# A change to a kernel

A Trainium2 kernel in raw Bass. Each change is traced through the code before it is run; then its result is given, and at the end why.

## The inputs

From the reference program:

~~~python
D_MODEL = 1024
BATCH = 1
SEQ = 256
DEPTH = 2
GRID_W = 64
CTX_LEN = 256
RET_HEADS = 4
RET_DK = 128
RET_DV = 256
RET_CHUNK = 128
RET_GAMMA_EXP0 = 5
NA_HEADS = 8
NA_DH = 64
NA_KH_MAX = 8
NA_KW = 16
FOU_GROUPS = 4
FOU_DG = 128
N_BRANCH = 3
D_FF = 2816
ROPE_BASE = 10000.0
LN_EPS = 1e-6
RET_QK_W = RET_HEADS * RET_DK
RET_V_W = RET_HEADS * RET_DV
NA_W = NA_HEADS * NA_DH
FOU_W = FOU_GROUPS * FOU_DG
SPLIT_SIZES = (RET_QK_W, RET_QK_W, RET_V_W, RET_V_W, NA_W, NA_W, NA_W, FOU_W, N_BRANCH * D_MODEL)
SPLIT_POINTS = tuple(sum(SPLIT_SIZES[:i + 1]) for i in range(len(SPLIT_SIZES) - 1))
D_IN = sum(SPLIT_SIZES)
DEEPNORM_ALPHA = (2 * DEPTH) ** 0.25
DEEPNORM_BETA = (8 * DEPTH) ** -0.25
kernel_name = 'hybrid_retention_natten_fnet_prefix_trunk'
~~~

The reference program's inputs, by name, type and shape:

~~~text
x: float32 [1, 256, 1024]
c: float32 [1, 1024]
ctx: float32 [1, 256, 1024]
c_ctx: float32 [1024]
ada_w: float32 [2, 1024, 9216]
ada_b: float32 [2, 9216]
ln_w: float32 [2, 3, 1024]
ln_b: float32 [2, 3, 1024]
ffa_w1: float32 [2, 1024, 2816]
ffa_w3: float32 [2, 1024, 2816]
ffa_w2: float32 [2, 2816, 1024]
mix_w_in: float32 [2, 1024, 8192]
ret_decay_logit: float32 [2, 2, 4]
ret_gn_w: float32 [2, 1024]
ret_gn_b: float32 [2, 1024]
ret_w_out: float32 [2, 1024, 1024]
na_rpb: float32 [2, 8, 15, 31]
na_w_out: float32 [2, 512, 1024]
fou_w_out: float32 [2, 512, 1024]
mix_w_o: float32 [2, 1024, 1024]
ffb_w1: float32 [2, 1024, 2816]
ffb_w3: float32 [2, 1024, 2816]
ffb_w2: float32 [2, 2816, 1024]
~~~

## The kernel

This version passes the check below. Parts that the changes do not touch are left out, as marked.

~~~python
import itertools
from contextlib import ExitStack
import concourse.bass as bass
from concourse import mybir
F32 = mybir.dt.float32
F32R = mybir.dt.float32r
ALU = mybir.AluOpType
ACT = mybir.ActivationFunctionType
AXX = mybir.AxisListType.X
P = 128
D = 1024
KD = D // P
SEQ = CTX = 256
TOK = SEQ + CTX
NT = TOK // P
LT = SEQ // P
DEPTH = 2
FF = 2816
KF = FF // P
GRID_W = 64
ROWS = SEQ // GRID_W
RH, DK, DV = 4, 128, 256
NH, DH = 8, 64
FG = 4
RPB_R, RPB_C = 15, 31
TAB = 128
EPS = 1e-6
ALPHA = float((2 * DEPTH) ** 0.25)
C_RQ, C_RK, C_RV, C_RG = 0, 512, 1024, 2048
C_NQ, C_NK, C_NV, C_FU, C_GT = 3072, 3584, 4096, 4608, 5120
RING = 4
TAIL = RING
UN = 1024
FFN_IT = KF // 2
SUBS = 3 * DEPTH
AR = 2
FFN_ADA = (2, 1, 1, 2, 1, 1, 0) * 3 + (0,)
N_FIRST = 2 * KD
N_FFN = FFN_IT * 4
def plan():
    at, u = {}, 0
    def put(name, n):
        nonlocal u
        at[name] = u
        u += n
    put("first", N_FIRST)
    for l in range(DEPTH):
        put(("w13", 3 * l), N_FFN)
        put(("w2", 3 * l), KF)
        put(("ret_in", l), 4 * 4)
        put(("rv", l), 8)
        put(("fu", l), 4)
        put(("na_in", l), 2 * 4)
        put(("nv", l), 4)
        put(("merge", l), 8 * 5)
        put(("wo", l), 8)
        put(("w13", 3 * l + 2), N_FFN)
        put(("w2", 3 * l + 2), KF)
    at["end"] = u
    return at
def trunk(nc, io, out):
    AT = plan()
    END = AT["end"]
    ctx = ExitStack()
    with ctx:
        def sem(name):
            return ctx.enter_context(nc.semaphore(name))
        def sb(name, shape, dt=F32, scope=ctx):
            return scope.enter_context(nc.sbuf_tensor(name, shape, dt))
        ps = ctx.enter_context(nc.psum_tensor("ps", [P, 8, 512], F32))
# ... lines 71 to 83 left out
        c2 = sb("c2", [P, 2, KD])
# ... lines 85 to 93 left out
        raw = sb("raw", [P, RING, UN])
# ... lines 95 to 102 left out
        def transition(scope):
            return (sb("lnw" + scope.tag, [P, D], scope=scope), sb("lnb" + scope.tag, [P, D], scope=scope),
                    sb("tA" + scope.tag, [P, 2, D], scope=scope), sb("tB" + scope.tag, [P, NT, D], scope=scope))
# ... lines 106 to 151 left out
        tab = nc.dram_tensor("rpb_table", [DEPTH, NH, RPB_R, TAB], F32).ap()
        loaded = [sem(f"loaded{i}") for i in range(RING)]
        w_rounded, w_split, unit_done = sem("w_rounded"), sem("w_split"), sem("unit_done")
        c_in, ident_in, const_in, pad_zero, pad_in, tab_in, dist_in, dft_in, adab_in = [
            sem(n) for n in ("c_in", "ident_in", "const_in", "pad_zero", "pad_in", "tab_in", "dist_in", "dft_in", "adab_in")]
        x_in, tables_set, c_sig, c_silu = [sem(n) for n in ("x_in", "tables_set", "c_sig", "c_silu")]
        lg_abs, lg_exp, lg_ready = sem("lg_abs"), sem("lg_exp"), sem("lg_ready")
        ada_loaded = [sem(f"ada_loaded{i}") for i in range(AR)]
        ada_step, adab_turned, adab_copied, adab_ready = [sem(n) for n in ("ada_step", "adab_turned", "adab_copied", "adab_ready")]
        gbias_in, first_mm, ada_mm, gate_ready, mods_ready = [sem(n) for n in ("gbias_in", "first_mm", "ada_mm", "gate_ready", "mods_ready")]
# ... lines 162 to 181 left out
        def tiles(i):
            return NT if i < SUBS - 2 else LT
        def htiles(i):
            return NT if i < SUBS - 1 else LT
        def post0(i):
            return sum(tiles(j) for j in range(i))
        def pre0(i):
            return sum(htiles(j) for j in range(i))
        def y0(i):
            return sum(tiles(j) - 1 for j in range(i))
        def width(i):
            return tiles(i) * P
        def mid(l):
            return TOK if l < DEPTH - 1 else SEQ
        ffns = [i for i in range(SUBS) if i % 3 != 1]
        def ff0(i):
            return KF * ffns.index(i)
        def stage0(i):
            return sum(KF if j % 3 != 1 else KD for j in range(i))
        IN_A = 28
        r_items = [[(h, s) for h in range(RH) for s in range(2 if l < DEPTH - 1 else 1)] for l in range(DEPTH)]
        n_items = [[(h, s, q) for h in range(NH) for s in range(2 if l < DEPTH - 1 else 1) for q in range(LT)]
                   for l in range(DEPTH)]
        f_items = [[(gr, s) for gr in range(FG) for s in range(2 if l < DEPTH - 1 else 1)] for l in range(DEPTH)]
        r0 = [0, len(r_items[0])]
        n0 = [0, len(n_items[0])]
        f0 = [0, len(f_items[0])]
        N_CONST = 10
        SCORE_BANKS = (0, 1, 6)
        def streams(i):
            return 2 if tiles(i) == NT else 1
        def early(l):
            return 2 // (len(r_items[l]) // RH)
        def key_n(item):
            return TOK if item[1] == 0 else CTX
        def chunks(i):
            return [(i, 2)] + ([(i + 1, 0), (i + 1, 1)] if i + 1 < SUBS else [])
        def ada0(i):
            return KD * sum(len(chunks(j)) for j in range(i))
        def gate_halves(i):
            return 2 * sum(streams(j) for j in range(i))
        def chunk_streams(s, w):
            return streams(s) if w == 2 else htiles(s) // LT
        def ada_sums(i):
            return gate_halves(i) + 2 * i
        MERGE_ADA = KD + 2
        ada_ops = list(itertools.accumulate((chunk_streams(s, w) for i in range(SUBS) for s, w in chunks(i) for _ in range(KD)),
                                            initial=0))
        def load_bias(queue, l, h):
            for r in range(ROWS):
                row = (l * NH + h) * RPB_R + 7 - r
                src = bass.AP(tab.tensor, offset=row * TAB, ap=[[1, GRID_W], [TAB, ROWS], [1, GRID_W]])
                part = (r % 2) * GRID_W
                queue.dma_start(bias[part:part + GRID_W, h % 2, r // 2, :].rearrange("p (r c) -> p r c", r=ROWS), src)\
                     .then_inc(bias_in[h % 2], 16)
        block = ctx.enter_context(nc.Block())
        @block.sync
        def _(sp):
            def unit(u, src):
                if u >= N_FIRST + RING:
                    sp.wait_ge(w_split, u - RING + 1)
                elif u >= RING:
                    sp.wait_ge(unit_done, u - RING + 1)
                s = u % RING
                k = src.shape[1]
                sp.dma_start(raw[:, s, :].rearrange("p (k n) -> p k n", k=k), src).then_inc(loaded[s], 16)
            def ada_load(i, n):
                s, w = chunks(i)[n // KD]
                kt, m = n % KD, ada0(i) + n
                if m >= AR:
                    sp.wait_ge(ada_step, ada_ops[m - AR + 1])
                sp.dma_start(araw[:, m % AR, :], io["ada_w"][s // 3, kt * P:(kt + 1) * P, bass.ds((s % 3 * 3 + w) * D, D)])\
                  .then_inc(ada_loaded[m % AR], 16)
            def gate_bias(i):
                if i:
                    sp.wait_ge(gate_ready, gate_halves(i))
                c = (i % 3 * 3 + 2) * D
                sp.dma_start(gbias[:], io["ada_b"][i // 3, c:c + D].partition_broadcast(P)).then_inc(gbias_in, 16)
            def rows(w, c0, n, k0=0, k1=KD):
                return w[k0 * P:k1 * P, bass.ds(c0, n)].rearrange("(k p) n -> p k n", p=P)
            sp.dma_start(c2[:, 0, :], io["c"].rearrange("a (k p) -> p (a k)", p=P), allow_slow_non_contiguous=True).then_inc(c_in, 16)
            sp.dma_start(c2[:, 1, :], io["c_ctx"].rearrange("(k p) -> p k", p=P), allow_slow_non_contiguous=True).then_inc(c_in, 16)
            for u in range(N_FIRST):
                unit(u, rows(io["ada_w"][0], u * P, P))
            def ln_params(i, T):
                lnw, lnb = T[0], T[1]
                if i % 3 == 1:
                    sp.wait_ge(unit_done, AT["wo", i // 3])
                elif i >= 1:
                    sp.wait_ge(ff_mul, 2 + ff0(i) + 1)
                sp.dma_start(lnw[:], io["ln_w"][i // 3, i % 3].partition_broadcast(P)).then_inc(ln_in, 16)
                sp.dma_start(lnb[:], io["ln_b"][i // 3, i % 3].partition_broadcast(P)).then_inc(ln_in, 16)
            def ffn(i):
                l, w = i // 3, "ffa" if i % 3 == 0 else "ffb"
                w1, w3, w2 = io[w + "_w1"][l], io[w + "_w3"][l], io[w + "_w2"][l]
                u = AT["w13", i]
                gate_bias(i)
                n_ada = KD * len(chunks(i))
                issued = 0
                for p in range(KF):
                    unit(u + 2 * p, rows(w1, p * P, P))
                    upto = min(n_ada, sum(FFN_ADA[:max(p - 4, 0)]) + AR)
                    for n in range(issued, upto):
                        ada_load(i, n)
                    issued = upto
                    unit(u + 2 * p + 1, rows(w3, p * P, P))
# ... lines 288 to 340 left out
            for t in range(LT):
                sp.wait_ge(x_ready, post0(SUBS - 1) + t + 1)
                sp.dma_start(out[0, t * P:(t + 1) * P, :], x[:, t, :]).then_inc(stored, 16)
            sp.wait_ge(stored, 16 * LT)
        @block.scalar
        def _(act):
            A = nc.scalar
            def rounded(u):
                if u >= END:
                    return
                s = u % RING
                act.wait_ge(loaded[s], 16 * (u // RING + 1))
                act.wait_ge(unit_done, u - RING + 1)
                A.activation(wh[:, s, :], raw[:, s, :], ACT.Copy).then_inc(w_rounded, 1)
            def norm(i, tB, u):
                def pre_scale(t):
                    act.wait_ge(pre_rstd, pre0(i) + t + 1)
                    A.activation(tB[:, t], x[:, t], ACT.Identity, scale=mv[:, 1, t, 2:3],
                                 bias=mv[:, 1, t, 3:4]).then_inc(pre_norm, 1)
                def modulate(t):
                    act.wait_ge(h_turned, pre0(i) + t + 1)
                    y = ps[:, 2 * t:2 * t + 2].rearrange("p a n -> p (a n)").rearrange("p (k n) -> p k n", k=KD)
                    s = t // LT
                    for k in range(KD):
                        ins = A.activation(tB[:, t, k * P:(k + 1) * P], y[:, k], ACT.Identity, scale=modT[:, i % 2, 1, k, s:s + 1],
                                           bias=modT[:, i % 2, 0, k, s:s + 1])
                    ins.then_inc(h_mod, 1)
                def round_h(t):
                    if t < NT - 1:
                        act.wait_ge(h_mod, (NT - 1) * i + t + 1)
                    else:
                        act.wait_ge(h_mod_last, i + 1)
                    A.activation(hh[:, :, t * P:(t + 1) * P], tB[:, t].rearrange("p (k n) -> p k n", k=KD),
                                 ACT.Copy).then_inc(h_hi, 1)
                n = htiles(i)
                if i == 0:
                    for t in range(n):
                        pre_scale(t)
                    for j in range(RING):
                        rounded(N_FIRST + j)
                else:
                    for t in range(LT):
                        pre_scale(t)
                        for j in range(2):
                            rounded(u + 2 * t + j)
                act.wait_ge(mods_ready, 2 * (i + 1))
                for t in range(LT):
                    modulate(t)
                    round_h(t)
                if i > 0:
                    for t in range(LT, n):
                        pre_scale(t)
                for t in range(LT, n):
                    if t < NT - 1:
                        modulate(t)
                    round_h(t)
            def form_b(i, u, src, n, ready, base, per):
                N = width(i)
                sh_ = (stage_m if i % 3 == 1 else stage_f)[0]
                for k0 in range(n):
                    if k0 >= TAIL:
                        rounded(u + RING + k0 - TAIL)
                    act.wait_ge(ready, base + per * (k0 + 1))
                    if k0 >= TAIL:
                        act.wait_ge(unit_done, u + k0 - TAIL + 1)
                    A.activation(sh_[:, k0 % TAIL, 0:N], src[:, k0, 0:N], ACT.Copy).then_inc(stage_hi, 1)
            def ffn(i):
                N = htiles(i) * P
                u, m = AT["w13", i], ff0(i)
                for p in range(KF):
                    v, j = u + 2 * p, p % 2
                    rounded(v + 4)
                    act.wait_ge(unit_done, v + 1)
                    act.wait_ge(ff_mul, m + p + 1)
                    A.activation(T_ffn[2][:, j, 0:N], ps[:, 2 * j, 0:N], ACT.Sigmoid).then_inc(ff_sig, 1)
                    rounded(v + 5)
                form_b(i, AT["w2", i], g, KF, ff_mul, 2 + m, 1)
            def decay(l, h):
                f, b = 2 * l * RH + h, (2 * l + 1) * RH + h
                act.wait_ge(dec_arg, RH * l + h + 1)
                if RH * l + h >= 1:
                    act.wait_ge(dec_ready, RH * l + h)
                A.activation(dec[:, h % 2, 0:2], dec[:, h % 2, 0:2], ACT.Exp)
                A.activation(dec2[:], dist[:, 2], ACT.Exp, scale=small[:, 5, f:f + 1])
                A.activation(dec[:, h % 2, 2:4], dist[:, 3], ACT.Exp, scale=small[:, 5, b:b + 1]).then_inc(dec_exp, 1)
            def retention(l):
                items, b = r_items[l], r0[l]
                per = len(items) // RH
                for h in range(1, early(l)):
                    decay(l, h)
                for t in range(len(items)):
                    act.wait_ge(r_out, b + t + 1)
                    if t >= 1:
                        act.wait_ge(r_var, b + t)
                    A.activation(rq2[:], ps[:, 4 + t % 3].rearrange("p (a n) -> p a n", a=2), ACT.Square).then_inc(r_sq, 1)
                    if t + 2 < len(items) and (t + 2) % per == 0 and (t + 2) // per >= early(l):
                        decay(l, (t + 2) // per)
# ... lines 438 to 461 left out
            def mixer(l):
                i, N = 3 * l + 1, mid(l)
                u = AT["ret_in", l]
                for j in range(16):
                    rounded(u + 4 + j)
                act.dma_start(dist[:], io["k_dist"]).then_inc(dist_in, 16)
                act.dma_start(dft_d[:], io["k_dft_d"]).then_inc(dft_in, 16)
                act.dma_start(dft_n[:], io["k_dft_n"]).then_inc(dft_in, 16)
                for p in range(4):
                    act.wait_ge(in_copied, 4 + IN_A * l + 2 * p + 2)
# ... lines 472 to 494 left out
                for t in range(NT):
                    act.wait_ge(*((nv_tile, (NT - 1) * l + t + 1) if t < NT - 1 else (unit_done, u + 4)))
                    A.copy(nv[:, t], ps[:, t]).then_inc(nv_copied, 1)
                attention(l, N)
# ... lines 499 to 501 left out
                def gate(v, mm, w):
                    act.wait_ge(unit_done, v + 2 * w + 1)
                    act.wait_ge(g_sum, 40 * l + 5 * mm + 2 * w + 1)
                    A.activation(sg[:, w, 0:N], ps[:, (0, 2, 5)[w], 0:N], ACT.Sigmoid).then_inc(g_sig, 1)
# ... lines 506 to 518 left out
            for t in range(LT):
                act.dma_start(x[:, t, :], io["x"][0, t * P:(t + 1) * P, :]).then_inc(x_in, 16)
                act.dma_start(x[:, LT + t, :], io["ctx"][0, t * P:(t + 1) * P, :]).then_inc(x_in, 16)
            act.wait_ge(c_in, 32)
            A.activation(c2s, c2[:], ACT.Sigmoid).then_inc(c_sig, 1)
            act.dma_start(ident[:], io["k_ident"]).then_inc(ident_in, 16)
            for l in range(DEPTH):
                act.dma_start(adarow[:, l, :], io["ada_b"][l].rearrange("(r c) -> r c", c=P)).then_inc(adab_in, 16)
            act.wait_ge(pad_zero, 1)
            for l in range(DEPTH):
                act.dma_start(pad[:, l, 48:48 + RPB_C], io["na_rpb"][l].rearrange("h r c -> (h r) c")).then_inc(pad_in, 16)
            norm(0, T_ffn[3], N_FIRST)
            for dst, name in ((flip, "k_flip"), (swap, "k_swap"), (ropeC, "k_rope_c"), (ropeS, "k_rope_s"), (wmask, "k_wmask")):
                act.dma_start(dst[:], io[name]).then_inc(const_in, 16)
            for l in range(DEPTH):
                act.dma_start(gnw[:, l, :], io["ret_gn_w"][l].rearrange("(k p) -> p k", p=P), allow_slow_non_contiguous=True).then_inc(const_in, 16)
                act.dma_start(gnb[:, l, :], io["ret_gn_b"][l].rearrange("(k p) -> p k", p=P), allow_slow_non_contiguous=True).then_inc(const_in, 16)
            act.dma_start(lgt[:], io["ret_decay_logit"].rearrange("l d h -> (l d h)").partition_broadcast(P)).then_inc(const_in, 16)
            act.wait_ge(pad_in, 16 * DEPTH)
            for l in range(DEPTH):
# ... lines 539 to 553 left out
        def _(pool):
            G = nc.gpsimd
            steps = [0]
            def link(ins):
                steps[0] += 1
                ins.then_inc(pool_step, 1)
                pool.wait_ge(pool_step, steps[0])
            def rstd(which, t, done):
                m = mv[:, which, t]
                link(G.tensor_scalar(m[:, 1:2], m[:, 1:2], EPS, None, ALU.add))
                ins = G.tensor_tensor(m[:, 2:3], m[:, 1:2], nhalf[:, 0:1], ALU.pow)
                if which == 0:
                    ins.then_inc(done, 1)
                    return
                link(ins)
                link(G.tensor_tensor(m[:, 3:4], m[:, 0:1], m[:, 2:3], ALU.mult))
                G.tensor_scalar(m[:, 3:4], m[:, 3:4], -1.0, None, ALU.mult).then_inc(done, 1)
            def norm(i, post, pre):
                npost, npre = tiles(i - 1) if post else 0, htiles(i) if pre else 0
                for t in range(max(npost, npre) + 1):
                    if t < npost:
                        pool.wait_ge(post_stat, post0(i - 1) + t + 1)
                        rstd(0, t, post_rstd)
                    if 1 <= t <= npre:
                        pool.wait_ge(pre_stat, pre0(i) + t)
                        rstd(1, t - 1, pre_rstd)
# ... lines 580 to 596 left out
        def _(dve):
            V = nc.vector
            steps = [0]
            def link(ins):
                steps[0] += 1
                ins.then_inc(dve_step, 1)
                dve.wait_ge(dve_step, steps[0])
            def f(ap):
                return ap.bitcast(F32)
            def split(u):
                if u >= END:
                    return
                dve.wait_ge(w_rounded, u + 1)
                s = u % RING
                V.tensor_tensor(wl[:, s, :], raw[:, s, :], f(wh[:, s, :]), ALU.subtract).then_inc(w_split, 1)
            def ada(i, n):
                s, w = chunks(i)[n // KD]
                kt, m = n % KD, ada0(i) + n
                dve.wait_ge(ada_loaded[m % AR], 16 * (m // AR + 1))
                for st in range(chunk_streams(s, w)):
                    c = c2[:, st, kt:kt + 1]
                    if kt == 0:
                        if m:
                            dve.wait_ge(ada_mm, ada_sums(i) + (0, gate_halves(i + 1) - gate_halves(i), gate_halves(i + 1) - gate_halves(i) + 1)[n // KD])
                        ins = V.tensor_scalar(acc[:, st], araw[:, m % AR], c, None, ALU.mult)
                    else:
                        dve.wait_ge(ada_step, ada_ops[m - 1] + st + 1)
                        ins = V.scalar_tensor_tensor(out=acc[:, st], in0=araw[:, m % AR], scalar=c, in1=acc[:, st], op0=ALU.mult, op1=ALU.add)
                    ins.then_inc(ada_step, 1)
            def take_gates(i, st, banks):
                dve.wait_ge(gbias_in, 16 * (i + 1))
                for h in range(2):
                    dve.wait_ge(ada_mm, ada_sums(i) + 2 * st + h + 1)
                    w = slice(h * 512, (h + 1) * 512)
                    V.scalar_tensor_tensor(out=gateB[:, st, w], in0=ps[:, banks[h], :], scalar=float(DV), in1=gbias[:, w], op0=ALU.mult,
                                           op1=ALU.add).then_inc(gate_ready, 1)
            def take_mods(s, w, bank, scale):
                ns = htiles(s) // LT
                c = s % 3 * 3 * KD + w * KD
                y = ps[:, bank, w * 2 * KD:(w + 1) * 2 * KD].rearrange("p (k s) -> p k s", k=KD)
                b = adaT[:, s // 3, c:c + KD].unsqueeze(2).broadcast_to([P, KD, ns])
                V.scalar_tensor_tensor(out=modT[:, s % 2, w, :, 0:ns], in0=y[:, :, 0:ns], scalar=scale, in1=b, op0=ALU.mult,
                                       op1=ALU.add).then_inc(mods_ready, 1)
            def next_mods(i, w, bank):
                dve.wait_ge(ada_mm, ada_sums(i + 1) - 1 + w)
                take_mods(i + 1, w, bank, float(DV))
            def norm(i, T, post, pre, y_done):
# ... lines 644 to 647 left out
                def stats(src, which, t, done):
                    for k in range(2):
                        ins = V.bn_stats(st[:, which, t % 2, 6 * k:6 * k + 6], src[:, k * 512:(k + 1) * 512])
                    link(ins)
                    V.bn_aggr(mv[:, which, t, 0:2], st[:, which, t % 2, 0:12]).then_inc(done, 1)
                def residual(t):
                    a = tA[:, t % 2]
                    if t < tiles(i - 1) - 1:
                        dve.wait_ge(y_tile, y0(i - 1) + t + 1)
                    else:
                        dve.wait_ge(unit_done, y_done)
                    dve.wait_ge(gate_ready, gate_halves(i))
                    link(V.scalar_tensor_tensor(out=a, in0=ps[:, 2 * t:2 * t + 2].rearrange("p a n -> p (a n)"),
                                                scalar=1.0 if (i - 1) % 3 == 1 else 0.5, in1=gateB[:, t // LT], op0=ALU.mult, op1=ALU.mult))
                    link(V.scalar_tensor_tensor(out=a, in0=x[:, t], scalar=ALPHA, in1=a, op0=ALU.mult, op1=ALU.add))
                    stats(a, 0, t, post_stat)
                def affine(t):
                    a = tA[:, t % 2]
                    dve.wait_ge(post_rstd, post0(i - 1) + t + 1)
                    link(V.scalar_tensor_tensor(out=a, in0=a, scalar=mv[:, 0, t, 0:1], in1=lnw[:], op0=ALU.subtract, op1=ALU.mult))
                    V.scalar_tensor_tensor(out=x[:, t], in0=a, scalar=mv[:, 0, t, 2:3], in1=lnb[:], op0=ALU.mult,
                                           op1=ALU.add).then_inc(x_ready, 1)
                    dve.wait_ge(x_ready, post0(i - 1) + t + 1)
                def rest(t):
                    dve.wait_ge(h_hi, pre0(i) + t + 1)
                    V.tensor_tensor(hl[:, :, t * P:(t + 1) * P], tB[:, t].rearrange("p (k n) -> p k n", k=KD),
                                    f(hh[:, :, t * P:(t + 1) * P]), ALU.subtract).then_inc(h_lo, 1)
                def modulate(t):
                    dve.wait_ge(h_turned, pre0(i) + t + 1)
                    dve.wait_ge(mods_ready, 2 * (i + 1))
                    y = ps[:, 2 * t:2 * t + 2].rearrange("p a n -> p (a n)").rearrange("p (k n) -> p k n", k=KD)
                    s = t // LT
                    for k in range(KD):
                        ins = V.tensor_scalar(tB[:, t, k * P:(k + 1) * P], y[:, k], modT[:, i % 2, 1, k, s:s + 1],
                                              modT[:, i % 2, 0, k, s:s + 1], ALU.mult, ALU.add)
                    ins.then_inc(h_mod_last, 1)
                def front(t):
                    if post:
                        affine(t)
                    if pre and t < npre:
                        stats(x[:, t], 1, t, pre_stat)
                if i == 0:
                    dve.wait_ge(x_in, 16 * NT)
                    for t in range(npre):
                        front(t)
                    dve.wait_ge(adab_turned, DEPTH)
                    V.tensor_copy(adaT[:].rearrange("p l r -> p (l r)"), ps[:, 6, 0:DEPTH * 72]).then_inc(adab_copied, 1)
                    dve.wait_ge(adab_copied, 1)
                    for l in range(DEPTH):
                        b = adaT[:, l].rearrange("p (s w k) -> p s w k", w=3, k=KD)[:, :, 1, :]
                        ins = V.tensor_scalar(b, b, 1.0, None, ALU.add)
                    link(ins)
                    for w in range(2):
                        dve.wait_ge(unit_done, (w + 1) * KD)
                        take_mods(0, w, 7 - 2 * w, 1.0)
                    for j in range(RING):
                        split(N_FIRST + j)
                    for t in range(LT):
                        rest(t)
                else:
                    u = y_done
                    residual(0)
                    residual(1)
                    front(0)
                    if npost > LT:
                        residual(2)
                    front(1)
                    if pre:
                        split(u)
                        split(u + 1)
                    if npost > LT:
                        residual(3)
                    if pre:
# ... lines 721 to 730 left out
            def form_b(i, u, src, n):
                N, b = width(i), stage0(i)
                sh_, sl_ = stage_m if i % 3 == 1 else stage_f
                for k0 in range(n):
                    if k0 >= TAIL:
                        split(u + RING + k0 - TAIL)
                    dve.wait_ge(stage_hi, b + k0 + 1)
                    V.tensor_tensor(sl_[:, k0 % TAIL, 0:N], src[:, k0, 0:N], f(sh_[:, k0 % TAIL, 0:N]), ALU.subtract).then_inc(stage_lo, 1)
            def ffn(i):
                N = htiles(i) * P
                u, m = AT["w13", i], ff0(i)
                n_ada, n = KD * len(chunks(i)), 0
                for p in range(KF):
# ... lines 744 to 749 left out
                    dve.wait_ge(ff_gate, m + p + 1)
                    dve.wait_ge(unit_done, v + 2)
                    V.tensor_tensor(g[:, p, 0:N], sgb, ps[:, 2 * j + 1, 0:N], ALU.mult).then_inc(ff_mul, 1)
                    if p == 7:
# ... lines 754 to 764 left out
            def rope(l, k):
                t = kq[:, k, 0:SEQ]
                dve.wait_ge(rope_mm, 8 * l + k + 1)
                V.tensor_tensor(rq2[:, k % 2], ps[:, 5 + k % 2, 0:SEQ], ropeS[:], ALU.mult)
                link(V.tensor_tensor(t, t, ropeC[:], ALU.mult))
                V.tensor_tensor(t, t, rq2[:, k % 2], ALU.add).then_inc(rope_done, 1)
            def dec_first(l, h):
                ff_, bb = 2 * l * RH + h, (2 * l + 1) * RH + h
                d = dec[:, h % 2, 0:2]
                link(V.tensor_scalar(d, dist[:, 0], small[:, 5, ff_:ff_ + 1], None, ALU.mult))
                V.scalar_tensor_tensor(out=d, in0=dist[:, 1], scalar=small[:, 5, bb:bb + 1], in1=d, op0=ALU.mult,
                                       op1=ALU.add).then_inc(dec_arg, 1)
            def decays(l):
                dve.wait_ge(dist_in, 16 * (l + 1))
                for h in range(early(l)):
                    dec_first(l, h)
# ... lines 781 to 796 left out
                def variance(t):
                    dve.wait_ge(r_var, b + t + 1)
                    V.tensor_scalar(rve[:, t % 2], ps[:, 7, SEQ:SEQ + LT], EPS, None, ALU.add).then_inc(r_vare, 1)
                def diagonal(t):
                    dve.wait_ge(r_rstd, b + t + 1)
                    for q in range(LT):
                        ins = V.tensor_scalar(rr[:, t % 2, q], ident[:], rve[:, t % 2, q:q + 1], float(DV), ALU.mult, ALU.mult)
                    ins.then_inc(r_diag, 1)
                def scale(t):
                    dve.wait_ge(r_spread, b + t + 1)
                    V.tensor_copy(rsp[:], ps[:, 7, 0:SEQ]).then_inc(r_taken, 1)
                    dve.wait_ge(r_taken, b + t + 1)
                    dve.wait_ge(r_sq, b + t + 1)
                    for a in range(2):
                        ins = V.tensor_tensor(ro[:, a], ps[:, 4 + t % 3, a * SEQ:(a + 1) * SEQ], rsp[:], ALU.mult)
                    ins.then_inc(r_used, 1)
                    dve.wait_ge(r_used, b + t + 1)
                def finish(t):
                    h, s = items[t]
                    for a in range(2):
                        k = 2 * h + a
                        ins = V.tensor_scalar(ro[:, a], ro[:, a], gnw[:, l, k:k + 1], gnb[:, l, k:k + 1], ALU.mult, ALU.add)
                    link(ins)
                    w = rgz[:, 2 * h:2 * h + 2, s * SEQ:(s + 1) * SEQ]
                    V.tensor_tensor(w, w, ro[:], ALU.mult).then_inc(r_fin, 1)
# ... lines 822 to 840 left out
                def invert(t):
                    dve.wait_ge(n_exp, b + t + 1)
                    if t >= 3:
                        dve.wait_ge(n_turn, b + t - 2)
                    link(V.reciprocal(nmax[:, t % 3, 3:4], nmax[:, t % 3, 2:3]))
                    V.tensor_scalar(jd[:, t % 3], flip[:] if items[t][1] == 0 else ident[:], nmax[:, t % 3, 3:4], None,
                                    ALU.mult).then_inc(n_jd, 1)
                def maximum(t):
                    h, s, q = items[t]
                    y = ps[:, SCORE_BANKS[t % 3]]
                    dve.wait_ge(n_score, b + t + 1)
                    if s == 0:
                        if q == 0:
                            dve.wait_ge(bias_masked, NH * l + h + 1)
                        link(V.tensor_tensor(y[:, 0:SEQ], y[:, 0:SEQ], bias[:, h % 2, q], ALU.add))
                    link(V.tensor_reduce(nmax[:, t % 3, 0:1], y[:, 0:key_n(items[t])], AXX, ALU.max))
                    V.tensor_scalar(nmax[:, t % 3, 1:2], nmax[:, t % 3, 0:1], -1.0, None, ALU.mult).then_inc(n_max, 1)
# ... lines 858 to 868 left out
            def copy_in(dst, u, idx):
                dve.wait_ge(unit_done, u + 1)
                V.tensor_copy(dst, ps[:, idx % 4, 0:dst.shape[-1]]).then_inc(in_copied, 1)
            def mixer(l):
# ... lines 873 to 891 left out
                for t in range(NT):
                    if t < NT - 1:
                        dve.wait_ge(rv_tile, (NT - 1) * l + t + 1)
                    else:
                        dve.wait_ge(unit_done, u + KD)
                    y = ps[:, 2 * t:2 * t + 2].rearrange("p a n -> p (a n)").rearrange("p (h n) -> p h n", h=RH)
                    m = vmean[:, t % 2]
                    link(V.tensor_reduce(m, y, AXX, ALU.add))
                    link(V.tensor_scalar(m, m, 1.0 / DV, None, ALU.mult))
                    V.tensor_tensor(rv[:, t].rearrange("p (h n) -> p h n", h=RH), y,
                                    m.unsqueeze(2).broadcast_to([P, RH, DV]), ALU.subtract).then_inc(rv_copied, 1)
                retention(l)
                for j in range(4):
# ... lines 905 to 922 left out
                for j in range(4):
                    split(u + 4 + j + 4)
                    dve.wait_ge(unit_done, u + 4 + j + 1)
                    d = nkq[:, 1, j]
                    ins = V.tensor_scalar(d[:, 0:SEQ].rearrange("p (r c) -> p r c", c=GRID_W)[:, :, ::-1],
# ... lines 928 to 943 left out
                for mm in range(KD):
                    v, q = u + 5 * mm, 5 + 40 * l + 5 * mm
                    z = rgz[:, mm, 0:N]
                    def gated(w, out, bank, uu):
                        dve.wait_ge(g_sig, 3 + 24 * l + 3 * mm + w + 1)
                        dve.wait_ge(unit_done, v + uu)
                        V.tensor_tensor(out, sg[:, w, 0:N], ps[:, bank, 0:N], ALU.mult).then_inc(g_sum, 1)
                    split(v + 4)
# ... lines 952 to 958 left out
                        gated(w, sg[:, w, 0:N], bank, 4)
                        dve.wait_ge(g_sum, q + 2 + 2 * n)
                        V.tensor_tensor(z, z, sg[:, w, 0:N], ALU.add).then_inc(g_sum, 1)
                        dve.wait_ge(g_sum, q + 3 + 2 * n)
                    if mm == 3:
                        next_mods(i, 0, 6)
                    if mm == 7:
                        next_mods(i, 1, 7)
                    else:
                        for n in range(2):
                            ada(i, MERGE_ADA + 2 * mm + n)
                form_b(i, AT["wo", l], rgz, KD)
            dve.sem_inc(ff_mul, 2)
            dve.sem_inc(in_copied, 4)
            dve.sem_inc(g_sum, 5)
            dve.sem_inc(w_split, N_FIRST)
            dve.wait_ge(c_sig, 1)
            V.tensor_tensor(c2[:], c2[:], c2s, ALU.mult).then_inc(c_silu, 1)
            norm(0, T_ffn, False, True, 0)
            dve.wait_ge(lg_exp, 1)
            link(V.tensor_scalar(small[:, 2], small[:, 1], 2.0, None, ALU.add))
            link(V.reciprocal(small[:, 3], small[:, 2]))
            link(V.tensor_tensor(small[:, 2], small[:, 1], small[:, 3], ALU.mult))
            link(V.tensor_tensor(small[:, 3], small[:, 2], small[:, 2], ALU.mult))
            link(V.tensor_scalar(small[:, 4], small[:, 3], 1.0 / 15, None, ALU.mult))
            for c in (13, 11, 9, 7, 5, 3):
                link(V.scalar_tensor_tensor(out=small[:, 4], in0=small[:, 4], scalar=1.0 / c, in1=small[:, 3],
                                            op0=ALU.add, op1=ALU.mult))
            link(V.tensor_scalar(small[:, 4], small[:, 4], 1.0, -2.0, ALU.add, ALU.mult))
            link(V.tensor_tensor(small[:, 4], small[:, 4], small[:, 2], ALU.mult))
            V.scalar_tensor_tensor(out=small[:, 5], in0=lgt[:], scalar=0.0, in1=small[:, 4], op0=ALU.min,
                                   op1=ALU.add).then_inc(lg_ready, 1)
            dve.wait_ge(lg_ready, 1)
            for l in range(DEPTH):
                ffn(3 * l)
                norm(3 * l + 1, T_ffn, True, True, AT["ret_in", l])
                mixer(l)
                norm(3 * l + 2, T_mix, True, True, AT["w13", 3 * l + 2])
                ffn(3 * l + 2)
                norm(3 * l + 3, T_ffn, True, 3 * l + 3 < SUBS, AT["w13", 3 * l + 3] if 3 * l + 3 < SUBS else END)
        @block.tensor
        def _(pe):
            T = nc.tensor
            def three(out, a, b, start, stop):
                T.matmul(out, a[0], b[0], start=start, stop=False)
                T.matmul(out, a[0], b[1], start=False, stop=False)
                return T.matmul(out, a[1], b[0], start=False, stop=stop)
            def ready(u):
                pe.wait_ge(w_split, u + 1)
            def form_a(u, bank, src, n, kts=KD, row=0, last=True, n0=0):
                s = u % RING
                if row == 0:
                    ready(u)
                for kt in range(kts):
                    c = (row + kt) * P
                    ins = three(ps[:, bank, n0:n], (wh[:, s, c:c + P], wl[:, s, c:c + P]),
                                (src[0][:, kt, n0:n], src[1][:, kt, n0:n]), kt == 0, kt == kts - 1)
                if last:
                    ins.then_inc(unit_done, 1)
            def first(u):
                s, w, k = u % RING, u // KD, u % KD
                pe.wait_ge(loaded[s], 16 * (u // RING + 1))
                c = 2 * (w * KD + k)
                for kt in range(KD):
                    ins = T.matmul(ps[:, 7 - 2 * w, c:c + 2], raw[:, s, kt * P:(kt + 1) * P], c2[:, :, kt], start=kt == 0, stop=kt == KD - 1)
                ins.then_inc(unit_done, 1)
            def ada_gates(i, st, banks):
                pe.wait_ge(ada_step, ada_ops[ada0(i) + KD])
                for h in range(2):
                    T.matmul(ps[:, banks[h], :], mean256[:], acc[:, st, h * 512:(h + 1) * 512], start=True, stop=True).then_inc(ada_mm, 1)
            def ada_mods(i, w, bank):
                pe.wait_ge(ada_step, ada_ops[ada0(i) + (w + 2) * KD])
                for k in range(KD):
                    for st in range(htiles(i + 1) // LT):
                        c = 2 * (w * KD + k) + st
                        ins = T.matmul(ps[:, bank, c:c + 1], acc[:, st, k * P:(k + 1) * P], mean256[:, 0:1], start=True, stop=True)
                ins.then_inc(ada_mm, 1)
            def turn(i, t):
                tB = (T_mix if i % 3 == 2 else T_ffn)[3]
                pe.wait_ge(pre_norm, pre0(i) + t + 1)
                for k in range(KD):
                    ins = T.transpose(ps[:, 2 * t + k // 4, (k % 4) * P:(k % 4 + 1) * P], tB[:, t, k * P:(k + 1) * P], ident[:])
                ins.then_inc(h_turned, 1)
            def begin(i, units):
                if i:
                    turn(i, 0)
                    turn(i, 1)
                pe.wait_ge(h_lo, pre0(i) + LT)
                if htiles(i) == LT:
                    for u, bank in units:
# ... lines 1049 to 1058 left out
            def form_b(i, u, n, made, count):
                b = stage0(i)
                sh_, sl_ = stage_m if i % 3 == 1 else stage_f
                def product(k0, t, first=False, last=False):
                    s = (u + k0) % RING
                    a = (sh_[:, k0 % TAIL, t * P:(t + 1) * P], sl_[:, k0 % TAIL, t * P:(t + 1) * P])
                    for h in range(2):
                        w = slice(h * 512, (h + 1) * 512)
                        ins = three(ps[:, 2 * t + h, :], a, (wh[:, s, w], wl[:, s, w]), first, last)
                    return ins
                def staged(k0):
                    pe.wait_ge(w_split, u + k0 + 1)
                    pe.wait_ge(stage_lo, b + k0 + 1)
                staged(0)
                late = (0, 1) if i % 3 != 1 else (2, 3)
                for t in [t for t in range(tiles(i)) if t not in late] + [t for t in range(tiles(i)) if t in late]:
                    if t == late[0]:
                        pe.wait_ge(made, count)
                    ins = product(0, t, first=True)
                ins.then_inc(unit_done, 1)
                for k0 in range(1, n - TAIL):
                    staged(k0)
                    for t in range(tiles(i)):
                        ins = product(k0, t)
                    ins.then_inc(unit_done, 1)
                for t in range(tiles(i)):
                    for k0 in range(n - TAIL, n):
# ... lines 1086 to 1088 left out
                        if t == tiles(i) - 1:
                            ins.then_inc(unit_done, 1)
                        elif k0 == n - 1:
                            ins.then_inc(y_tile, 1)
            def ffn(i):
# ... lines 1094 to 1096 left out
                for p in range(KF):
# ... lines 1098 to 1105 left out
                    if i + 1 < SUBS and p == 13:
                        pe.wait_ge(gate_ready, gate_halves(i + 1))
                        ada_mods(i, 0, 4)
                    if i + 1 < SUBS and p == 20:
                        ada_mods(i, 1, 5)
                pe.wait_ge(gate_ready, gate_halves(i + 1))
                if i + 1 < SUBS:
                    pe.wait_ge(mods_ready, 2 * (i + 2))
                form_b(i, AT["w2", i], KF, ff_mul, 2 + m + KF)
            def token_form(u, n, width_, tile_done, between={}):
                kt_per = UN // width_
                def product(k, t):
                    s = (u + k) % RING
                    for kk in range(kt_per):
                        kt = k * kt_per + kk
                        a = (hh[:, kt, t * P:(t + 1) * P], hl[:, kt, t * P:(t + 1) * P])
                        for h in range(width_ // 512):
                            w = slice(kk * 512 + h * 512, kk * 512 + (h + 1) * 512)
                            ins = three(ps[:, t * (width_ // 512) + h, :], a, (wh[:, s, w], wl[:, s, w]),
                                        kt == 0, kt == KD - 1)
                    return ins
                for k in range(n - TAIL):
                    ready(u + k)
                    for t in range(NT):
                        ins = product(k, t)
                    ins.then_inc(unit_done, 1)
                for t in range(NT):
                    for k in range(n - TAIL, n):
# ... lines 1134 to 1136 left out
                        if t == NT - 1:
                            ins.then_inc(unit_done, 1)
                        elif k == n - 1:
                            ins.then_inc(tile_done, 1)
# ... lines 1141 to 1144 left out
                def scores(t):
                    h, s = items[t]
                    if t >= 2:
                        pe.wait_ge(r_prob, b + t - 1)
                    for j, kt in enumerate(range(NT) if s == 0 else range(LT, NT)):
                        ins = T.matmul(ps[:, 2 * (t % 2) + j // 2, (j % 2) * SEQ:(j % 2 + 1) * SEQ],
                                       kq[:, h, kt * P:(kt + 1) * P], kq[:, 4 + h, s * SEQ:(s + 1) * SEQ],
                                       start=True, stop=True)
                    ins.then_inc(r_score, 1)
                def values(t):
                    h, s = items[t]
                    pe.wait_ge(r_prob, b + t + 1)
                    if t >= 3:
                        pe.wait_ge(r_used, b + t - 2)
                    kts = list(range(NT) if s == 0 else range(LT, NT))
                    for a in range(2):
                        for j, kt in enumerate(kts):
                            c = h * DV + a * P
                            ins = T.matmul(ps[:, 4 + t % 3, a * SEQ:(a + 1) * SEQ], rv[:, kt, c:c + P], rp[:, t % 2, j],
                                           start=j == 0, stop=j == len(kts) - 1)
                    ins.then_inc(r_out, 1)
                def variance(t):
                    pe.wait_ge(r_sq, b + t + 1)
                    if t >= 1:
                        pe.wait_ge(r_taken, b + t)
                    for q in range(LT):
                        for a in range(2):
                            ins = T.matmul(ps[:, 7, SEQ + q:SEQ + q + 1], rq2[:, a, q * P:(q + 1) * P], mean256[:, 0:1],
                                           start=a == 0, stop=a == 1)
                    ins.then_inc(r_var, 1)
                def spread(t):
                    pe.wait_ge(r_diag, b + t + 1)
                    T.matmul(ps[:, 7, 0:SEQ], mean256[:], rr[:, t % 2].rearrange("p q n -> p (q n)"), start=True, stop=True)\
                     .then_inc(r_spread, 1)
# ... lines 1179 to 1197 left out
                def scores(t):
                    h, s, q = items[t]
                    if t >= 3:
                        pe.wait_ge(n_exp, b + t - 2)
                    p0 = DH * (h % 2)
                    c = s * SEQ + q * P
                    T.matmul(ps[:, SCORE_BANKS[t % 3], 0:key_n(items[t])], nkq[p0:p0 + DH, 1, h // 2, c:c + P],
                             nkq[p0:p0 + DH, 0, h // 2, s * SEQ:TOK], start=True, stop=True).then_inc(n_score, 1)
                def turned(t):
                    pe.wait_ge(n_jd, b + t + 1)
                    if t >= 2:
                        pe.wait_ge(n_turnc, b + t - 1)
                    for j in range(key_n(items[t]) // P):
                        w = slice(j * P, (j + 1) * P)
                        ins = T.matmul(ps[:, 2 + t % 2, w], prob[:, t % 3, w], jd[:, t % 3], start=True, stop=True)
                    ins.then_inc(n_turn, 1)
                def values(t):
                    h, s, q = items[t]
                    pr = h // 2
                    pe.wait_ge(n_turnc, b + t + 1)
                    if t % (2 * per) == 0 and pr >= 2:
                        pe.wait_ge(n_lo, 4 * l + pr - 1)
                    p0, c = DH * (h % 2), s * SEQ + q * P
                    kts = list(range(NT) if s == 0 else range(LT, NT))
                    for j, kt in enumerate(kts):
                        ins = T.matmul(ps[p0:p0 + DH, 4 + pr % 2, c:c + P], nv[:, kt, h * DH:(h + 1) * DH],
                                       probT[:, t % 2, j * P:(j + 1) * P], start=j == 0, stop=j == len(kts) - 1)
                    ins.then_inc(n_out, 1)
# ... lines 1226 to 1232 left out
            def mixer(l):
                i, N, src = 3 * l + 1, mid(l), (hh, hl)
                c0 = IN_A * l + 1
                def inputs(u, idx, n, fresh=True):
                    for j in range(4):
                        if j or fresh:
                            pe.wait_ge(in_copied, c0 + idx + j)
                            form_a(u + j, j, src, n)
                        if KD < idx + j < 2 * KD:
                            rope(idx + j - KD - 1)
                def rope(k):
                    pe.wait_ge(in_copied, c0 + 3 + KD + k + 1)
                    if k >= 2:
                        pe.wait_ge(rope_done, 8 * l + k - 1)
                    T.matmul(ps[:, 5 + k % 2, 0:SEQ], swap[:], kq[:, k, 0:SEQ], start=True, stop=True).then_inc(rope_mm, 1)
# ... lines 1248 to 1295 left out
                pe.wait_ge(nv_copied, NT * (l + 1))
                pe.wait_ge(gate_ready, gate_halves(i + 1))
                attention(l)
                u = AT["merge", l]
# ... lines 1300 to 1315 left out
                        pe.wait_ge(n_lo, 4 * (l + 1))
                    form_a(v + 3, 3, (ah, al), N, kts=4, last=False)
                    form_a(v + 3, 4, (fh, fl), N, kts=4, row=4)
                    pe.wait_ge(g_sig, sgn + 3)
                    form_a(v + 4, 5, src, N)
                pe.wait_ge(mods_ready, 2 * (i + 2))
                form_b(i, AT["wo", l], KD, g_sum, 5 + 40 * (l + 1))
            pe.wait_ge(c_silu, 1)
            for u in range(RING):
                first(u)
            pe.wait_ge(ident_in, 16)
            pe.wait_ge(adab_in, 16 * DEPTH)
            for l in range(DEPTH):
                T.transpose(ps[:, 6, l * 72:(l + 1) * 72], adarow[:, l, :], ident[0:72, 0:72]).then_inc(adab_turned, 1)
            for u in range(RING, N_FIRST):
                first(u)
            turn(0, 0)
            turn(0, 1)
            pe.wait_ge(mods_ready, 2)
            pe.wait_ge(adab_copied, 1)
            turn(0, 2)
            turn(0, 3)
            for l in range(DEPTH):
                ffn(3 * l)
                mixer(l)
                ffn(3 * l + 2)
def constants():
    import numpy as np
    f32 = np.float32
    k = {"k_ident": np.eye(P, dtype=f32)}
    flip = np.zeros((P, P), f32)
    for r in range(P // GRID_W):
        for c in range(GRID_W):
            flip[r * GRID_W + GRID_W - 1 - c, r * GRID_W + c] = 1
    k["k_flip"] = flip
    swap = np.zeros((P, P), f32)
    C, S = np.zeros((P, SEQ), f32), np.zeros((P, SEQ), f32)
# ... lines 1353 to 1383 left out
_INS = ['x', 'c', 'ctx', 'c_ctx', 'ada_w', 'ada_b', 'ln_w', 'ln_b', 'ffa_w1', 'ffa_w3', 'ffa_w2', 'mix_w_in',
        'ret_decay_logit', 'ret_gn_w', 'ret_gn_b', 'ret_w_out', 'na_rpb', 'mix_w_o',
        'ffb_w1', 'ffb_w3', 'ffb_w2']
def kernel(**inputs):
# ... lines 1388 to 1391 left out
    arrays, io = {}, {}
    both = [("na_fou_w_out", np.concatenate([inputs["na_w_out"], inputs["fou_w_out"]], axis=1))]
    for name, a in [(n, inputs[n]) for n in _INS] + both + list(constants().items()):
        a = np.ascontiguousarray(a)
        arrays[f"in_{name}"] = a
        io[name] = nc.dram_tensor(f"in_{name}", a.shape, mybir.dt.from_np(a.dtype), kind="ExternalInput").ap()
    out = nc.dram_tensor("out_0", (1, SEQ, D), F32, kind="ExternalOutput").ap()
# ... lines 1399 to 1402 left out
~~~

## The check

Each version is built for the chip and then run in the instruction-level simulator with its race detector on. The run must end, and the outputs must be finite and agree with the reference within bounds. A version can fail by a data race, a semaphore race, a deadlock, NaN or inf, wrong values, a read of memory that it has not written, or a refusal by the build. The simulator fills memory that was never written with NaN and refuses most reads of bytes that still belong to an earlier tile. The race detector takes semaphore waits and drains, with what follows from them, as order. Queue order serves between TensorE's matmuls and transposes, except in the row-tile case below; on another engine it does not order a compute instruction's write after an earlier compute instruction's read, whatever the distance. It also counts as data races, when nothing orders them, two engines on one PSUM bank and 32-partition quadrant, reads included; two matmuls from different row tiles of one tiling mode into one bank and quadrant; and two Pool instructions in which different Q7 cores both read or both write the same 16 partitions, the cores being counted from each operand's start partition. A wait on an engine's compute instruction covers its earlier compute instructions. Most reads of SBUF or PSUM bytes last written under another tensor's name are refused, padding included.

## Change 1, to the kernel above

~~~diff
--- before.py
+++ after.py
@@ -35,7 +35,7 @@
 SUBS = 3 * DEPTH
 AR = 2
 FFN_ADA = (2, 1, 1, 2, 1, 1, 0) * 3 + (0,)
-N_FIRST = 2 * KD
+N_FIRST = KD
 N_FFN = FFN_IT * 4
 def plan():
     at, u = {}, 0
@@ -215,17 +215,19 @@
         def key_n(item):
             return TOK if item[1] == 0 else CTX
         def chunks(i):
+            if i < 0:
+                return [(0, 0)]
             return [(i, 2)] + ([(i + 1, 0), (i + 1, 1)] if i + 1 < SUBS else [])
         def ada0(i):
-            return KD * sum(len(chunks(j)) for j in range(i))
+            return KD * sum(len(chunks(j)) for j in range(-1, i))
         def gate_halves(i):
             return 2 * sum(streams(j) for j in range(i))
         def chunk_streams(s, w):
             return streams(s) if w == 2 else htiles(s) // LT
         def ada_sums(i):
-            return gate_halves(i) + 2 * i
+            return 1 + gate_halves(i) + 2 * i
         MERGE_ADA = KD + 2
-        ada_ops = list(itertools.accumulate((chunk_streams(s, w) for i in range(SUBS) for s, w in chunks(i) for _ in range(KD)),
+        ada_ops = list(itertools.accumulate((chunk_streams(s, w) for i in range(-1, SUBS) for s, w in chunks(i) for _ in range(KD)),
                                             initial=0))
         def load_bias(queue, l, h):
             for r in range(ROWS):
@@ -262,7 +264,8 @@
             sp.dma_start(c2[:, 0, :], io["c"].rearrange("a (k p) -> p (a k)", p=P), allow_slow_non_contiguous=True).then_inc(c_in, 16)
             sp.dma_start(c2[:, 1, :], io["c_ctx"].rearrange("(k p) -> p k", p=P), allow_slow_non_contiguous=True).then_inc(c_in, 16)
             for u in range(N_FIRST):
-                unit(u, rows(io["ada_w"][0], u * P, P))
+                ada_load(-1, u)
+                unit(u, rows(io["ada_w"][0], D + u * P, P))
             def ln_params(i, T):
                 lnw, lnb = T[0], T[1]
                 if i % 3 == 1:
@@ -687,9 +690,13 @@
                     if pre and t < npre:
                         stats(x[:, t], 1, t, pre_stat)
                 if i == 0:
+                    ada(-1, 0)
                     dve.wait_ge(x_in, 16 * NT)
                     for t in range(npre):
                         front(t)
+                        ada(-1, 1 + t)
+                    for n in range(1 + npre, KD):
+                        ada(-1, n)
                     dve.wait_ge(adab_turned, DEPTH)
                     V.tensor_copy(adaT[:].rearrange("p l r -> p (l r)"), ps[:, 6, 0:DEPTH * 72]).then_inc(adab_copied, 1)
                     dve.wait_ge(adab_copied, 1)
@@ -697,9 +704,10 @@
                         b = adaT[:, l].rearrange("p (s w k) -> p s w k", w=3, k=KD)[:, :, 1, :]
                         ins = V.tensor_scalar(b, b, 1.0, None, ALU.add)
                     link(ins)
-                    for w in range(2):
-                        dve.wait_ge(unit_done, (w + 1) * KD)
-                        take_mods(0, w, 7 - 2 * w, 1.0)
+                    dve.wait_ge(unit_done, N_FIRST)
+                    take_mods(0, 1, 5, 1.0)
+                    dve.wait_ge(ada_mm, 1)
+                    take_mods(0, 0, 7, float(DV))
                     for j in range(RING):
                         split(N_FIRST + j)
                     for t in range(LT):
@@ -974,6 +982,7 @@
             dve.sem_inc(w_split, N_FIRST)
             dve.wait_ge(c_sig, 1)
             V.tensor_tensor(c2[:], c2[:], c2s, ALU.mult).then_inc(c_silu, 1)
+            dve.wait_ge(c_silu, 1)
             norm(0, T_ffn, False, True, 0)
             dve.wait_ge(lg_exp, 1)
             link(V.tensor_scalar(small[:, 2], small[:, 1], 2.0, None, ALU.add))
@@ -1016,18 +1025,18 @@
                 if last:
                     ins.then_inc(unit_done, 1)
             def first(u):
-                s, w, k = u % RING, u // KD, u % KD
+                s = u % RING
                 pe.wait_ge(loaded[s], 16 * (u // RING + 1))
-                c = 2 * (w * KD + k)
+                c = 2 * (KD + u)
                 for kt in range(KD):
-                    ins = T.matmul(ps[:, 7 - 2 * w, c:c + 2], raw[:, s, kt * P:(kt + 1) * P], c2[:, :, kt], start=kt == 0, stop=kt == KD - 1)
+                    ins = T.matmul(ps[:, 5, c:c + 2], raw[:, s, kt * P:(kt + 1) * P], c2[:, :, kt], start=kt == 0, stop=kt == KD - 1)
                 ins.then_inc(unit_done, 1)
             def ada_gates(i, st, banks):
                 pe.wait_ge(ada_step, ada_ops[ada0(i) + KD])
                 for h in range(2):
                     T.matmul(ps[:, banks[h], :], mean256[:], acc[:, st, h * 512:(h + 1) * 512], start=True, stop=True).then_inc(ada_mm, 1)
             def ada_mods(i, w, bank):
-                pe.wait_ge(ada_step, ada_ops[ada0(i) + (w + 2) * KD])
+                pe.wait_ge(ada_step, ada_ops[ada0(i) + (w + (2 if i >= 0 else 1)) * KD])
                 for k in range(KD):
                     for st in range(htiles(i + 1) // LT):
                         c = 2 * (w * KD + k) + st
@@ -1331,6 +1340,7 @@
                 first(u)
             turn(0, 0)
             turn(0, 1)
+            ada_mods(-1, 0, 7)
             pe.wait_ge(mods_ready, 2)
             pe.wait_ge(adab_copied, 1)
             turn(0, 2)
~~~

### Trace

1. The diff, hunk by hunk.
- `N_FIRST = KD`: 16 becomes 8. It moves every later unit index in `plan()`, `unit`, `rounded`, `split` and the initial `sem_inc(w_split, N_FIRST)`.
- `chunks(-1)`, `ada0`, `ada_sums`, `ada_ops`: one extra chunk (0, 0) of 8 loads, `araw` slots m % 2, `ada_step`, and one more `ada_mm`.
- sync: `ada_load(-1, u)` before each unit; units now read columns D + u*P.
- DVE norm(0): `ada(-1, n)` between `front(t)`; `take_mods(0, 1, 5, 1.0)`, then `take_mods(0, 0, 7, DV)`.
- DVE: a new `wait_ge(c_silu, 1)`.
- PE: `first` writes bank 5, columns 16 to 31; `ada_mods(-1, 0, 7)` is placed after turn(0, 1).

2. Index arithmetic. `ada0(-1)` is a sum over range(-1, -1) = 0. `ada0(0)` = 8 and `ada0(1)` = 8 + 24 = 32. `chunk_streams(0, 0)` = htiles(0)//LT = 4//2 = 2, so `ada_ops` begins 0, 2, ..., 16 at index 8. The index m over i and n agrees with this. `htiles` and `streams` are defined before `ada_ops`, as before. `gate_halves(-1)` is a sum over an empty range, 0. `ada_sums(-1)` = 1 + 0 - 2 = -1; is it used? In `ada(-1, n)`, the wait sits under `if m`, and kt == 0 occurs only at m = 0, so it is skipped.

3. `ada_mm` counts. After `ada_mods(-1)` the count is 1. `ada_sums(0)` = 1. In `ada(0, 0)` m = 8 and kt = 0, so it waits for `ada_mm` >= 1, the matmuls that read `acc`. `take_gates` waits `ada_sums(i) + 2st + h + 1` = 2 for the first half. `next_mods(0, w)`: `ada_sums(1) - 1 + w` = (1 + 4 + 2) - 1 + w = 6 + w. The increments are 1, four gates to 5, mods w=0 to 6, w=1 to 7. These agree.

4. `ada_step` in the loader. `ada_load(-1, u)`, m = u; for m >= 2 it waits `ada_ops[m - 1]`: m = 2 waits 2, which is both streams of chunk row 0. m = 7 waits 12, rows 0 to 5. Row 5 used slot 1, and so does m = 7. Correct. Source: s = 0, w = 0, column (0*3+0)*D = 0, shape [P, D]. Correct shift chunk. Then `ada_load(0, 0)`, m = 8, waits `ada_ops[7]` = 14; row 6 used slot 0. Correct. `ada_loaded[m % 2]` expects 16*(m//2 + 1), and the loads on a slot are issued one at a time behind DVE's consumption, so no shared count mixes two DMAs in flight.

5. Accumulation inside `ada(-1, n)`. For kt > 0 it waits `ada_ops[m-1] + st + 1`. For m = 1, st = 0: 0 + 1 = 1, the first `acc[:, 0]` write. For st = 1: 2. Each is the previous row's op for that stream. The scalar `c2[:, st, kt:kt+1]` was written by the DVE silu multiply; the new `dve.wait_ge(c_silu, 1)` covers that. `c2` column indices: `c2[:, 0, k]` is element k*P + p, and `araw` rows are kt*P to (kt+1)*P. They match.

6. Deadlock between sync and the rest at the start? Sync order: ada_load 0, unit 0, ada_load 1, unit 1, ada_load 2 (waits for DVE row 0), unit 2, and so on. Unit u for 4 <= u < 8 waits `unit_done >= u - 3`. PE first(0) needs loaded[0], which is issued, and `c_silu`. DVE row 0 runs after `c_silu` and before `x_in`. Row 1+t comes after front(t). `front(t)` for i = 0 has post false, only `stats`, which waits for nothing of Pool. x loads are on the scalar queue, issued first. Thus DVE rows proceed. ada_load 7 needs step 12, row 5: t = 4 does not exist with npre = 4, so rows 1 to 4 come in the loop and 5, 6, 7 after it. Neither requires PE. PE's adab transposes need `ident_in` and `adab_in` from the scalar queue, which waits only on `c_in` there. No cycle.

7. `stats` and `ada` on DVE share nothing except the engine. `stats` uses `link`; `dve_step` counts are unaffected because `ada` increments `ada_step`. The stat buffer `st[..., t % 2]` at t = 2 overwrites what bn_aggr of t = 0 read; the link after t = 1's bn_stats covers DVE instructions earlier than it, bn_aggr(0) included. The name `st` inside `ada` is its own loop variable. Does `npre` have the value 4? Its definition is left out; the old loop already used it as the tile count.

8. Bank 5 and 7 use. `first` writes ps[:, 5, 16 + 2u : 18 + 2u], u = 0..7, so columns 16 to 31. `take_mods(0, 1, 5)` reads w*2*KD = 16 to 32. Correct. Adaptation `b`: c = 8, chunk 1 with 1.0 added, as before. `ada_mods(-1, 0, 7)`: `ada_ops[ada0(-1) + (0 + 1)*8]` = `ada_ops[8]` = 16, both streams finished. htiles(0)//LT = 2. It writes columns 2k + st of bank 7, 0 to 15, by `acc[:, st, k*P:...]` times `mean256[:, 0:1]`. The value is the partition sum scaled by 1/256, and scale float(DV) restores it, as in `next_mods`. Is `mean256` written and awaited by then? Its writer is left out.

9. `mean256` ordering. In the old program the first reader was `ada_gates(0, ...)` in ffn(0), after `pe.wait_ge(h_lo, ...)`. Now the reader comes after turn(0, 1), whose waits are `pre_norm` >= 2, which follows from `pre_rstd` on Pool. `rstd` reads `nhalf` and Pool may set the constants earlier; a wait on Pool's `pre_rstd` covers Pool's earlier instructions. If `mean256` was memset on Pool before norm(0), the chain Pool → pre_rstd → ACT → pre_norm → PE orders it. A semaphore `tables_set` exists, but its use lies in left-out lines. If the memset were on DVE, it would likely show in the printed DVE prologue, which is printed fully from the `sem_inc` lines on; it is absent there. So Pool is likely, and the DVE's ada(-1) chain does not harm. Where Pool's memset stands cannot be seen.

10. PSUM collisions. turn(0, 0) writes banks 0, 1; turn(0, 1) banks 2, 3. Turn(0, 2) writes 4, 5 and turn(0, 3) writes 6, 7, after `mods_ready` >= 2, when both take_mods are complete, and after `adab_copied`. During DVE's read of bank 5, PE must not write it: `unit_done` >= 8 is the last `first`, and later PE writes go to banks 0 to 3 and 7. During DVE's read of bank 6, PE writes only banks 5, 0 to 3 and 7. During DVE's read of bank 7, `ada_mm` >= 1 is the last write there. No overlap. ACT modulation waits `mods_ready` >= 2 before touching banks 0 to 3.

11. Cycle on the mods? PE's turn(0, 0) needs `pre_norm` from ACT, needing `pre_rstd` from Pool and `pre_stat` from DVE's front. DVE then waits `ada_mm`, which needs turn(0, 1) and step 16. DVE issues all eight rows before that wait. ACT `pre_scale` for all four tiles precedes `rounded`. `rounded(8 + j)` waits loaded[(8+j)%4] >= 16*(2+1) = 48 for u = 8 and `unit_done >= u - 3` = 5..8; these come.

12. The ring. AT["first"] = 0, w13 of layer 0 starts at 8 = N_FIRST. 8 is a multiple of RING 4, so slots equal those before. Sync: u >= N_FIRST + RING = 12 waits `w_split` >= u - 3; w_split starts at 8, so u = 12 waits 9, split(8). Units 8..11 wait `unit_done` >= 5..8. `unit(8)` must be issued by sync: in ffn(0) `gate_bias(0)` has no wait. `ada_load(0, 0)` is issued after unit 8 and w3 unit 9; with `upto` = 2 for p = 0 the two loads come between unit 8 and unit 9. They wait `ada_step` >= 14 and 16, which DVE supplies before `ada_mm`. No cycle: ACT `rounded(9)` needs unit 9, which needs only that.

13. `c_silu` now has waiters PE and DVE, one increment. Mods order: the two `mods_ready` increments are both DVE. `take_mods(0, 0, 7, DV)` reads `adaT` chunk 0, unmodified by the +1. The +1 write is ordered by `link`. Bank 5's columns 16 to 31 and bank 7's 0 to 15 are both initialised by start=True matmuls, each a closed group: first(u) group to columns c:c+2 finishes before the next start. The flag clears bits, not data, as the Trainium skill's PSUM page says, so finished columns stay.

14. Memory of `araw`, `acc` at the start. Could either share bytes with `tA`, `tB`, `c2s` or `rq2` in a scope? `acc` and `araw` declarations are left out. Old loads of `araw` for ffn(0) could already start once units 8..11 were issued, early, with `T_ffn` live. `acc`, though, was first written in ffn(0), after norm(0). `c2s` is used as an AP without brackets (`A.activation(c2s, c2[:], ...)`), so it is a view of some other buffer, not seen. If it viewed `acc`, the new first write comes after `c_silu`, whose wait is after DVE's read of `c2s`, closing that. `adarow` is another early buffer read by PE's transposes; its home is left out. If it were a view of `acc`, DVE's early writes would race, but nothing printed shows that; it is indexed as `adarow[:, l, :]` with 72 partitions.

15. Weighing. Counts, banks, ring slots and values all close. Numerics: DVE fp32 sums with an fp32 matmul for the shift chunk use the same path as every later sublayer. The riskiest new access is `ada_mods(-1, 0, 7)`, reading `acc` and `mean256` and writing bank 7; `acc` is closed by `pe.wait_ge(ada_step, ada_ops[8])` and bank 7 by `dve.wait_ge(ada_mm, 1)` plus `mods_ready` >= 2 before turn(0, 3). The remaining doubt is the left-out homes of `mean256`, `adarow` and `c2s`. The forecast is a pass.

Verdict before the run: it passes the check (chance of passing: 77 in 100).

### Result

The version passed the check.

## Why change 1 passed

A near version failed with a data race:

~~~text
RaceCondition: Single-core race (core 0)
READ(c2) without proper synchronization with prior op WRITE(c2) which is DVE instruction #1, but this READ is only synchronized with DVE instructions through #0.
Prior Instruction I-4387 : DVE TensorTensor wait:S[c_sig]>=1 out=[dt.float32@c2_set:[[16, 128], [1, 16]]] in=[dt.float32@c2_set:[[16, 128], [1, 16]], dt.float32@nms_set:[[16, 128], [1, 16]]] op=AluOpType.mult  update:S[c_silu]++1
[cut]
~~~

From that version to this one:

~~~diff
--- before.py
+++ after.py
@@ -983,4 +983,5 @@
             dve.wait_ge(c_sig, 1)
             V.tensor_tensor(c2[:], c2[:], c2s, ALU.mult).then_inc(c_silu, 1)
+            dve.wait_ge(c_silu, 1)
             norm(0, T_ffn, False, True, 0)
             dve.wait_ge(lg_exp, 1)
@@ -1036,5 +1037,5 @@
                     T.matmul(ps[:, banks[h], :], mean256[:], acc[:, st, h * 512:(h + 1) * 512], start=True, stop=True).then_inc(ada_mm, 1)
             def ada_mods(i, w, bank):
-                pe.wait_ge(ada_step, ada_ops[ada0(i) + (w + 2) * KD])
+                pe.wait_ge(ada_step, ada_ops[ada0(i) + (w + (2 if i >= 0 else 1)) * KD])
                 for k in range(KD):
                     for st in range(htiles(i + 1) // LT):
~~~

The easiest place to break is the first new reader of `c2` on the vector engine. `ada(-1, 0)` takes `c2[:, st, kt:kt+1]` as its scalar right after the multiply that writes `c2`. Its only other wait, `ada_loaded`, concerns a DMA. The added `dve.wait_ge(c_silu, 1)` waits for that multiply. In the starting kernel, the `link` calls in `stats` came before the first `ada` and covered it.

The near version lacks that wait. Its message names the DVE TensorTensor that increments `c_silu` as the prior write, and a read synchronized "only ... through #0". The reader is cut, but is likely the first tensor_scalar of `ada(-1, 0)`. The deciding rule is the checker's, also in the Trainium skill's VectorE page: queue order does not make a same-engine read after a write safe, and a [P,1] operand can be read stale.

The second differing line matters too. With `(w + 2) * KD`, `ada_mods(-1, 0, 7)` would wait for `ada_ops[16]` = 32. The vector engine supplies only 16 before it waits for `ada_mm` >= 1 in `norm(0)`, a deadlock (not run; the race came first). With the factor 1 the wait is `ada_ops[8]` = 16, exactly chunk (0, 0).

On a chip. No chip run of this version is shown, and a pass in the simulator leaves that open.

The trace in hindsight. The forecast was right. Step 5 decided the race, closing the `c2` read with the new wait; step 8 recounted the wait of 16.

Step 6, "Neither requires PE", is false: `ada_load(-1, 5)` follows unit 4, which waits `unit_done` >= 1, and `ada_load(-1, 7)` follows unit 6, which waits 3. PE's first four `first` calls supply both, so no cycle arises.

Step 12, "needs only that", is false: unit 9 also waits `unit_done` >= 6. The same step first puts `ada_load(0, 0)` after unit 9, which is false; as it then says, the two loads come between units 8 and 9.

Step 14 is false that the old `araw` loads could start once units 8..11 were issued. In the starting kernel `N_FIRST` was 16, so `ada_load(0, 0)` followed unit 16, which waits `unit_done` >= 13.

Steps 9 and 14 rested on left-out lines. The near message shows `c2s` in `nms_set`, so it is read under that name. The pass settles the order of `mean256` and `adarow` for the simulator only.

To carry over. When a change moves a same-engine read of a small operand ahead of the waits that used to cover its writer, look for a wait on that writer's own semaphore. When a chunk list gets a special short first entry, recount each wait index that assumed the full list.
